# A change to a kernel

A Trainium2 kernel in raw Bass. Each change is traced through the code before it is run; then its result is given, and at the end why.

## The inputs

From the reference program:

~~~python
D_MODEL = 1024
BATCH = 1
SEQ = 128
DEPTH = 2
DEC_BATCH = 1
DEC_SEQ = 256
PAST_LEN = 128
GRID_W = 64
N_MIXERS = 2
EPS = 1e-6
N_MOD = 9
D_FF = 2816
FFN_RES = 0.5
D_RNN = 1280
RG_BLOCKS = 10
RG_BLOCK = D_RNN // RG_BLOCKS
CONV_W = 4
CONV_PAD_L = (CONV_W - 1) // 2
RG_C = 8.0
GLA_HEADS = 4
GLA_QK = D_MODEL // 2
GLA_V = D_MODEL
GLA_DK = GLA_QK // GLA_HEADS
GLA_DV = GLA_V // GLA_HEADS
GLA_RANK = 16
GLA_TAU = 16.0
GLA_CHUNK = 32
GLA_IN = 2 * GLA_QK + 2 * GLA_V + 2 * GLA_RANK
kernel_name = "hybrid_rglru_gla_diffusion_step"
~~~

The reference program's inputs, by name, type and shape:

~~~text
x_prompt: float32 [1, 128, 1024]
x_sample: float32 [1, 256, 1024]
c: float32 [1, 1024]
state_rglru: float32 [1, 1, 2, 1280]
state_gla: float32 [1, 1, 2, 4, 128, 256]
c_ctx: float32 [1024]
ada_w: float32 [2, 1024, 9216]
ada_b: float32 [2, 9216]
norm_g: float32 [2, 3, 1024]
ffn_w_in: float32 [2, 2, 1024, 5632]
ffn_w_out: float32 [2, 2, 2816, 1024]
rg_w_in: float32 [1, 1024, 2560]
rg_conv_w: float32 [1, 4, 1280]
rg_conv_b: float32 [1, 1280]
rg_w_a: float32 [1, 2, 10, 128, 128]
rg_b_a: float32 [1, 2, 1280]
rg_w_i: float32 [1, 2, 10, 128, 128]
rg_b_i: float32 [1, 2, 1280]
rg_lambda: float32 [1, 2, 1280]
rg_w_out: float32 [1, 1280, 1024]
gla_w_in: float32 [1, 1024, 3104]
gla_w_g2: float32 [1, 2, 16, 512]
gla_b_g: float32 [1, 2, 512]
gla_norm: float32 [1, 1024]
gla_w_out: float32 [1, 1024, 1024]
final_norm: float32 [1024]
~~~

## The kernel

This version passes the check below. Parts that the changes do not touch are left out, as marked.

~~~python
from contextlib import ExitStack
import numpy as np
import concourse.bass as bass
from concourse import mybir
F32 = mybir.dt.float32
F32R = mybir.dt.float32r
U8 = mybir.dt.uint8
ACT = mybir.ActivationFunctionType
ALU = mybir.AluOpType
P = 128
D = 1024
DC = D // P
TP, TS = 128, 256
T = TP + TS
# ... lines 15 to 21 left out
DR = 1280
RC = DR // P
CW = 4
HEADS = 4
DV = 256
RANK = 16
TAU = 16.0
QSCALE = float(P) ** -0.5
NT = T // P
LEVELS = [64, 32, 16, 8, 4, 2, 1]
NLEV = len(LEVELS)
RG_SEQ = [("x", 0), ("x", 1), ("x", 2), ("x", 3), ("x", 4), ("x", 5), ("g", 0), ("b", 0), ("g", 2), ("x", 6),
          ("b", 1), ("g", 3), ("x", 7), ("b", 2), ("g", 4), ("b", 3), ("x", 8), ("b", 4), ("g", 5), ("x", 9),
# ... lines 35 to 40 stand in the diff
X_AFTER_CONV = {4: 1, 5: 2, 6: 5, 7: 6, 8: 7, 9: 8}
B_BANK = [2, 3, 2, 3, 2, 3, 0, 2, 3, 1]
B_AFTER_CONV = {0: 3, 1: 4, 6: 9, 9: 10}
B_AFTER_GELU = {2: 1, 3: 2, 4: 3, 5: 4, 7: 5, 8: 6}
def gates_of(m):
    return (m, m + 1) if m in GATE_PAIRS else (m,)
def block_of(m):
    return RG_AT["g", m] if ("g", m) in RG_AT else RG_AT["g", m - 1]
RING = 4
KH = FC // 2
WMAX = KH * P
PHASES = [("ffn_in0", 2 * FC, DC * P), ("ffn_out0", 2 * DC, WMAX), ("rg", len(RG_SEQ), DC * P),
          ("rg_out", DC, RC * P),
          ("ffn_in1", 2 * FC, DC * P), ("ffn_out1", 2 * DC, WMAX),
          ("ffn_in2", 2 * FC, DC * P), ("ffn_out2", 2 * DC, WMAX),
          ("gla_qk", DC, DC * P), ("gla_v", DC, DC * P), ("gla_r", DC, DC * P), ("gla_out", DC, DC * P),
          ("ffn_in3", 2 * FC, DC * P), ("ffn_out3", 2 * DC, WMAX)]
BASE, WIDTH, COUNT = {}, [], {}
for _name, _n, _w in PHASES:
    assert _n % RING == 0
# ... lines 61 to 66 stand in the diff
ADA_TURN = [6, 4, 4]
ADA_LAST = [2, 4, 4]
ADA_IN = [ADA_TURNS * ADA_TURN[f] + ADA_LAST[f] for f in range(3)]
ADA_OUT = 2 * DC
ADA_OUT_AT = [0, 0, 1, 1, 1, 2, 1, 1, 1, 2, 1, 1, 1, 1, 1, 1]
assert sum(ADA_OUT_AT) == ADA_OUT
assert ADA_START + sum(ADA_IN) + 3 * ADA_OUT == 2 * ADA_PER_LAYER
ADA_RING = 2
SMALL = {}
_at = 0
for _name, _w in [("c", 2 * DC), ("ada_b", 2 * ADA_PER_LAYER), ("norm_g", 6 * DC), ("final_g", DC),
                  ("conv_w", RC * CW), ("conv_b", RC), ("gate_b", 4 * RC), ("lam", 2 * RC), ("h0", 2 * RC),
# ... lines 79 to 82 left out
def build(nc, d):
# ... lines 84 to 86 left out
    def sem(name):
        return ctx.enter_context(nc.semaphore(name))
    with ctx:
        x = sb("x", [P, DC, T])
        raw = sb("raw", [P, RING, WMAX])
        w_hi_sb = sb("w_hi_sb", [P, RING, WMAX], F32R)
        w_lo_sb = sb("w_lo_sb", [P, RING, WMAX], F32R)
# ... lines 94 to 103 left out
        rgc = sb("rgc", [P, 12, 2 * RC])
        rg_state = sb("rg_state", [P, 2, RC])
# ... lines 106 to 125 left out
        gate = sb("gate", [P, RC, T], F32, rg_scope)
        y32 = sb("y32", [P, RC, T], F32, rg_scope)
# ... lines 128 to 133 left out
        y_hi = sb("y_hi", [P, RC, T], F32R, rgy_scope)
        y_lo = sb("y_lo", [P, RC, T], F32R, rgy_scope)
# ... lines 136 to 167 left out
        at = 4 * DV
        bl = extra[:, at:at + 4 * HEADS].rearrange("p (h j) -> p h j", h=HEADS)
        ebl = extra[:, at + 4 * HEADS:at + 6 * HEADS].rearrange("p (h j) -> p h j", h=HEADS)
        at += 6 * HEADS
        zT = extra[0:2 * RANK, at:at + T]
# ... lines 173 to 177 left out
        bank = [ctx.enter_context(nc.psum_tensor(f"bank{i}", [P, 512], F32)) for i in range(4)]
# ... lines 179 to 212 left out
        w_loaded = [sem(f"w_loaded{s}") for s in range(RING)]
        w_hi = sem("w_hi")
        w_split = sem("w_split")
        w_used = sem("w_used")
# ... lines 217 to 249 left out
        conv_done = sem("conv_done")
        xchi_ready = sem("xchi_ready")
        xc_ready = sem("xc_ready")
        gate_done = sem("gate_done")
        tanh_a = sem("tanh_a")
        tanh_i = sem("tanh_i")
        gate_read = sem("gate_read")
        rg_root = sem("rg_root")
        rg_p = sem("rg_p")
        rg_q = sem("rg_q")
        rg_u = sem("rg_u")
        rg_first = sem("rg_first")
# ... lines 262 to 271 stand in the diff
        z_copied = sem("z_copied")
        zz_done = sem("zz_done")
        sp_ready = sem("sp_ready")
        neg_b_ready = sem("neg_b_ready")
        zz_drained = sem("zz_drained")
        b_ready = sem("b_ready")
        v_copied = sem("v_copied")
        d_ready = sem("d_ready")
        d_by_dve = sem("d_by_dve")
        e_ready = sem("e_ready")
        qkt_ready = sem("qkt_ready")
        s_done = sem("s_done")
# ... lines 284 to 323 left out
        STAGE_BEFORE = [None, "ffn_out0", "rg_out", "ffn_out1", "ffn_out2", "gla_out", "ffn_out3"]
# ... lines 325 to 364 left out
        def _(sp):
            def load_block(src, i, b):
                s = b % RING
                sp.dma_start(raw[:, s, 0:src.shape[2]],
                             src[bass.ds(RING * i + b, 1)].rearrange("a p k -> p (a k)")).then_inc(w_loaded[s], 16)
            def phase(name, src):
                base = BASE[name]
                start = 0 if base else 2
                with sp.Fori(start, COUNT[name] // RING) as i:
                    for b in range(RING):
                        sp.wait_ge(w_split, RING * i + (base + b - RING + 1))
                        load_block(src, i, b)
# ... lines 377 to 391 left out
            sp.wait_ge(w_split, 1)
            load_block(d["ffn_in"][0], 0, RING)
            sp.dma_start(extra[:, :], d["c_row"].to_broadcast([P, 2 * D])).then_inc(crow_loaded, 16)
            for b in range(RING + 1, 2 * RING):
                sp.wait_ge(w_split, b - RING + 1)
# ... lines 397 to 399 left out
            for n, (kind, m) in enumerate(RG_SEQ):
                s, g = n % RING, len(gates_of(m))
                sp.wait_ge(w_split, BASE["rg"] + n - RING + 1)
                if kind == "g":
                    sp.dma_start(raw[:, s, 0:g * 4 * P].rearrange("p (a k) -> p a k", a=g),
                                 d["rg_gates"][m:m + g].rearrange("a p k -> p a k")).then_inc(w_loaded[s], 16)
                else:
                    sp.dma_start(raw[:, s, 0:DC * P], d["rg_in"][2 * m + (kind == "b")]).then_inc(w_loaded[s], 16)
            phase("rg_out", d["rg_out"])
# ... lines 409 to 424 left out
        def _(pool):
# ... lines 426 to 433 left out
                with pool.Fori(0, n // ADA_RING) as i:
                    for b in range(ADA_RING):
                        pool.wait_ge(ada_used, ADA_RING * i + (first + b - ADA_RING + 1))
                        pool.wait_ge(consts, 1)
                        pool.dma_start(ada_raw[:, b, :],
                                       d["ada_w"][bass.ds(ADA_RING * i + (first + b), 1)].rearrange("a p k -> p (a k)")
                                       ).then_inc(ada_loaded[b], 16)
            def ada_load(n):
                pool.wait_ge(ada_used, n - ADA_RING + 1)
                pool.dma_start(ada_raw[:, n % ADA_RING, :], d["ada_w"][n]).then_inc(ada_loaded[n % ADA_RING], 16)
            def low_y(m):
# ... lines 445 to 450 stand in the diff
                n_ada += ADA_IN[f]
                if f == 0:
                    pool.wait_ge(w_used, BASE["ffn_out0"])
                    pool.dma_start(mask_in, d["masks"]).then_inc(masks_loaded, 16)
                for n in range(n_ada, n_ada + ADA_OUT):
# ... lines 456 to 462 stand in the diff
                for l, s in enumerate(LEVELS):
                    n = hd * NLEV + l
                    if of_dve(n):
                        continue
                    if n >= 4:
                        pn = n - 4
                        pool.wait_ge(s_done, pn // NLEV * (NLEV + 1) + pn % NLEV + 2)
                    f, b, eq, ek, ref_f, ref_b = halves(hd, s, n)
                    nc.gpsimd.tensor_tensor(eq[:, :, 1, :], f[:, :, 1, :], ref_f, ALU.subtract)
                    nc.gpsimd.tensor_tensor(eq[:, :, 0, :], b[:, :, 0, :], ref_b, ALU.subtract)
                    nc.gpsimd.tensor_tensor(ek[:, :, 0, :], ref_f, f[:, :, 0, :], ALU.subtract)
                    nc.gpsimd.tensor_tensor(ek[:, :, 1, :], ref_b, b[:, :, 1, :], ALU.subtract).then_inc(d_ready, 1)
        @block.tensor
        def _(pe):
            def tile(out, slot, ks, hi, lo, start, stop, at=0):
                for j, k in enumerate(ks):
                    w = slice((at + j) * P, (at + j + 1) * P)
                    pe.matmul(out, w_hi_sb[:, slot, w], hi[k], start=start and j == 0, stop=False)
                    pe.matmul(out, w_hi_sb[:, slot, w], lo[k], start=False, stop=False)
                    last = pe.matmul(out, w_lo_sb[:, slot, w], hi[k], start=False,
# ... lines 483 to 486 left out
            y_chunks = ([y_hi[:, k, :] for k in range(RC)], [y_lo[:, k, :] for k in range(RC)])
# ... lines 488 to 530 left out
            def arriving(base, ks, chunks, hi_ready, ready, n0, early=5, bank=bank, together=RING):
                for b in range(together):
                    pe.wait_ge(w_split, base + b + 1)
                for k in range(early):
                    w = slice(k * P, (k + 1) * P)
                    pe.wait_ge(hi_ready, n0 + k + 1)
                    if k == 0 and hi_ready is hhi_ready:
                        pe.wait_ge(h_prompt, n0 // DC + 1)
                    for b in range(together):
                        pe.matmul(bank[b][:, 0:T], w_hi_sb[:, b, w], chunks[0][k], start=k == 0, stop=False)
                        pe.matmul(bank[b][:, 0:T], w_lo_sb[:, b, w], chunks[0][k], start=False, stop=False)
                    pe.wait_ge(ready, n0 + k + 1)
                    for b in range(together):
                        pe.matmul(bank[b][:, 0:T], w_hi_sb[:, b, w], chunks[1][k], start=False, stop=False)
                pe.wait_ge(ready, n0 + len(ks))
                for b in range(together):
                    tile(bank[b][:, 0:T], b, ks[early:], *chunks, False, True, early).then_inc(w_used, 1)
                for b in range(together, RING):
                    pe.wait_ge(w_split, base + b + 1)
                    tile(bank[b][:, 0:T], b, ks, *chunks, True, True).then_inc(w_used, 1)
            def one_tile_blocks(name, chunks, ks, hi_ready, ready, n0, early=5, together=RING):
                base, n = BASE[name], COUNT[name]
                if base:
                    pe.wait_ge(drained, base)
                    arriving(base, ks, chunks, hi_ready, ready, n0, early, bank, together)
                else:
                    first_tiles()
                with pe.Fori(1, n // RING) as i:
                    for b in range(RING):
                        pe.wait_ge(drained, RING * i + (base + b - RING + 1))
                        pe.wait_ge(w_split, RING * i + (base + b + 1))
                        tile(bank[b][:, 0:T], b, ks, *chunks, True, True).then_inc(w_used, 1)
            def mod_row(k):
# ... lines 564 to 568 left out
                for j in range(DC):
                    for g in range(4):
                        cols = slice(32 * g, 32 * g + 32)
# ... lines 572 to 574 left out
            def first_tiles():
                def part(k, tiles):
                    w = slice(k * P, (k + 1) * P)
                    pe.wait_ge(hhi_ready, k + 1)
                    for b in tiles:
                        if k == 0:
                            pe.wait_ge(w_split, b + 1)
                        pe.matmul(bank[b][:, 0:T], w_hi_sb[:, b, w], h_chunks[0][k], start=k == 0, stop=False)
                        pe.matmul(bank[b][:, 0:T], w_lo_sb[:, b, w], h_chunks[0][k], start=False, stop=False)
                    pe.wait_ge(h_ready, k + 1)
                    for b in tiles:
                        last = pe.matmul(bank[b][:, 0:T], w_hi_sb[:, b, w], h_chunks[1][k], start=False, stop=k == DC - 1)
                        if k == DC - 1:
                            last.then_inc(w_used, 1)
# ... lines 589 to 610 left out
                pe.wait_ge(w_split, RING)
                tile(bank[fourth][:, 0:T], fourth, range(3), *h_chunks, True, False)
                part(DC - 1, three)
                tile(bank[fourth][:, 0:T], fourth, range(3, DC), *h_chunks, False, True, 3).then_inc(w_used, 1)
            def ffn_out(f):
                base, n = BASE[f"ffn_out{f}"], COUNT[f"ffn_out{f}"]
                with pe.Fori(0, n // RING) as i:
                    for b in range(RING):
# ... lines 619 to 623 left out
                        pe.wait_ge(w_split, RING * i + (base + b + 1))
                        tile(bank[t][:, 0:T], b, range(KH * half, KH * half + KH), *a_chunks,
                             half == 0, half == 1).then_inc(w_used, 1)
# ... lines 627 to 634 left out
            base = BASE["rg"]
            pe.wait_ge(drained, base)
            arriving(base, range(DC), h_chunks, hhi_ready, h_ready, DC, DC - 1, bank, RING - 1)
            def gate_tiles(mm):
                n = block_of(mm)
                pe.wait_ge(w_split, BASE["rg"] + n + 1)
                pe.wait_ge(xc_ready, mm + 1)
                at = 4 * (mm - RG_SEQ[n][1])
                for t, out in enumerate((6, 7, 4, 5)):
# ... lines 644 to 647 left out
                    last = tile(bank[out][:, 0:T], n % RING, [0], [xc_hi[:, mm % 3, :]], [xc_lo[:, mm % 3, :]],
                                True, True, at + t)
                    if t == 3 and mm == gates_of(RG_SEQ[n][1])[-1]:
                        last.then_inc(w_used, 1)
                    else:
                        last.then_inc(gate_done, 1)
            for n, (kind, m) in enumerate(RG_SEQ):
                if n < RING:
                    continue
                if (kind, m) in HALF_AHEAD_OF:
                    gate_tiles(HALF_AHEAD_OF[kind, m])
                pe.wait_ge(w_split, base + n + 1)
                if kind == "g":
                    for mm in gates_of(m):
                        if mm not in HALF_AHEAD_OF.values():
                            gate_tiles(mm)
                    continue
                if kind == "x":
                    out = X_BANK[m]
                    pe.wait_ge(conv_done, X_AFTER_CONV[m])
                else:
                    out = B_BANK[m]
                    if m in B_AFTER_CONV:
                        pe.wait_ge(conv_done, B_AFTER_CONV[m])
                    else:
# ... lines 673 to 681 stand in the diff
                tile(bank[b - RING][:, 0:T], b % RING, range(RC), *y_chunks, True, True).then_inc(w_used, 1)
            ffn(1, 2)
            ffn(2, 3)
            norm(4)
            base = BASE["gla_qk"]
            pe.wait_ge(drained, base)
            arriving(base, range(DC), h_chunks, hhi_ready, h_ready, DC * 4, DC - 1, bank, RING - 1)
            for k in range(DC):
                w = slice(2 * RANK * k, 2 * RANK * k + P)
                pe.matmul(bank[4][:, 0:T], wz_hi[:, w], h_hi[:, k, :], start=k == 0, stop=False)
                pe.matmul(bank[4][:, 0:T], wz_hi[:, w], h_lo[:, k, :], start=False, stop=False)
                last = pe.matmul(bank[4][:, 0:T], wz_lo[:, w], h_hi[:, k, :], start=False, stop=k == DC - 1)
            last.then_inc(z_done, 1)
            for b in range(RING, DC):
                pe.wait_ge(drained, base + b - RING + 1)
                pe.wait_ge(w_split, base + b + 1)
                tile(bank[b % RING][:, 0:T], b % RING, range(DC), *h_chunks, True, True).then_inc(w_used, 1)
# ... lines 699 to 701 left out
                for u in ZZ_AT[b - RING]:
                    hd, dr = u // 2, u % 2
                    if u >= 4:
                        pe.wait_ge(zz_drained, u - 3)
                    pe.matmul(bank[4 + u % 4][:, 0:T], wg2[:, dr, hd * P:(hd + 1) * P], zT, start=True,
                              stop=True).then_inc(zz_done, 1)
            def value_part(b, t):
                base = BASE["gla_v"]
                if t == 0:
                    pe.wait_ge(w_split, base + b + 1)
# ... lines 712 to 714 left out
                tok = slice(t * P, (t + 1) * P)
                if b == 0 and t == NT - 1:
                    pe.wait_ge(zz_drained, 2 * HEADS)
                for half in range(2):
                    out = bank[V_BANKS[2 * t + half]][:, :]
                    c = slice(512 * half, 512 * half + 512)
                    pe.matmul(out, h_hi[:, b, tok], w_hi_sb[:, s, c], start=b == 0, stop=False)
                    pe.matmul(out, h_hi[:, b, tok], w_lo_sb[:, s, c], start=False, stop=False)
                    last = pe.matmul(out, h_lo[:, b, tok], w_hi_sb[:, s, c], start=False, stop=b == DC - 1)
                if t == NT - 1:
                    last.then_inc(w_used, 1)
            def r_part(b, half):
                if half == 0:
# ... lines 728 to 731 left out
                    pe.wait_ge(w_split, BASE["gla_r"] + b + 1)
                ks = range(DC // 2 * half, DC // 2 * half + DC // 2)
                last = tile(bank[b % 2][:, 0:T], b % RING, ks, *h_chunks, half == 0, half == 1, ks[0])
                if half:
                    last.then_inc(w_used, 1)
            def level(n):
# ... lines 738 to 747 left out
                for t in range(NT):
                    tok = slice(t * P, (t + 1) * P)
# ... lines 750 to 771 left out
            def outputs(hd):
                pe.wait_ge(st_ready, hd + 1)
                pe.wait_ge(q_ready, hd + 1)
                pe.wait_ge(s_drained, (hd + 1) * (NLEV + 1))
                if hd:
                    pe.wait_ge(o_copied, hd)
                for c in range(2):
                    vc = slice(hd * DV + c * P, hd * DV + (c + 1) * P)
                    cs = slice(c * P, (c + 1) * P)
                    for t in range(NT):
                        tok = slice(t * P, (t + 1) * P)
                        out = bank[6 + c][:, tok]
                        last = pe.matmul(out, vt[:, t, vc], score_buf[hd % 3][:, tok], start=True, stop=t == 0)
                        if t:
                            stok = slice((t - 1) * P, t * P)
                            sf = s0[:, hd, 0, cs] if t == 1 else mst[:, 0, cs]
                            sbk = s0[:, hd, 1, cs] if t == 2 else mst[:, 1, cs]
                            pe.matmul(out, sf, qfb[:, 0, stok], start=False, stop=False)
                            last = pe.matmul(out, sbk, qfb[:, 1, stok], start=False, stop=True)
                last.then_inc(o_done, 1)
            def output_sums(hd, r_blocks):
# ... lines 793 to 795 left out
                for t in range(NT):
                    tok = slice(t * P, (t + 1) * P)
# ... lines 798 to 812 left out
            for s in range(2 * DC):
# ... lines 814 to 833 left out
                if s in OUT_AT:
                    outputs(OUT_AT.index(s))
# ... lines 836 to 839 left out
            base = BASE["gla_out"]
# ... lines 841 to 844 left out
            for b in range(RING - 1):
                pe.wait_ge(w_split, base + b + 1)
            for k in range(DC):
                if k == 4:
                    spread(HEADS - 1)
                w = slice(k * P, (k + 1) * P)
                pe.wait_ge(oghi, k + 1)
                for b in range(RING - 1):
                    out = bank[GLA_OUT_BANK[b]][:, 0:T]
                    pe.matmul(out, w_hi_sb[:, b, w], og_chunks[0][k], start=k == 0, stop=False)
                    pe.matmul(out, w_lo_sb[:, b, w], og_chunks[0][k], start=False, stop=False)
                pe.wait_ge(og_ready, k + 1)
                for b in range(RING - 1):
                    last = pe.matmul(bank[GLA_OUT_BANK[b]][:, 0:T], w_hi_sb[:, b, w], og_chunks[1][k], start=False,
                                     stop=k == DC - 1)
                    if k == DC - 1:
                        last.then_inc(w_used, 1)
            pe.wait_ge(r_copied, DC)
            for b in range(RING - 1, DC):
                pe.wait_ge(w_split, base + b + 1)
                if b >= RING:
                    pe.wait_ge(drained, base + b - RING + 1)
                tile(bank[GLA_OUT_BANK[b % RING]][:, 0:T], b % RING, range(DC), *og_chunks, True, True).then_inc(w_used, 1)
            ffn(3, 5)
            norm(6)
        @block.scalar
        def _(act):
            A = nc.scalar.activation
            seq = Seq(act, act_seq)
# ... lines 874 to 879 stand in the diff
                w = WIDTH[n]
                A(w_hi_sb[:, s, 0:w], raw[:, s, 0:w], ACT.Copy).then_inc(w_hi, 1)
            def ahead(n):
                if n + RING < BLOCKS:
                    hi_of(n + RING)
            def norm_stats(q):
                nc.scalar.preload_act_table_set("sqrt_and_others")
                act.wait_ge(x_sample, q)
                A(sq_last[:, TP:T], x[:, DC - 1, TP:T], ACT.Square).then_inc(sq_sample, 1)
                act.wait_ge(x_ready, DC * q)
                A(sq_last[:, 0:TP], x[:, DC - 1, 0:TP], ACT.Square).then_inc(sq_ready, 1)
# ... lines 891 to 946 left out
            def norm_apply(q, tables):
# ... lines 948 to 950 left out
                for m in range(DC):
                    high_h(q, m)
                    if m == LATE:
                        ahead(BASE[STAGE_BEFORE[q]] + COUNT[STAGE_BEFORE[q]] - 1)
# ... lines 955 to 957 left out
            def ffn_in(f):
                base = BASE[f"ffn_in{f}"]
                def turn(i, first=FC - 2):
                    off = 0 if i is None else i
                    for p in range(2):
                        pp = first + p if i is None else p
                        act.wait_ge(w_used, off * RING + (base + 2 * pp + 1))
# ... lines 965 to 973 left out
                        act.wait_ge(drained, off * RING + (base + 2 * pp + 2))
# ... lines 975 to 991 left out
            def only_weights(name, q=None, per=1):
                for b in range(COUNT[name] - 1):
                    ahead(BASE[name] + b)
# ... lines 995 to 1023 left out
            def key_factors(hd):
# ... lines 1025 to 1029 left out
                for j, (t, dr) in enumerate(((0, 0), (0, 1), (1, 0), (2, 1))):
                    last = A(kbar[:, j, :], bcum[:, hd, dr, t * P:(t + 1) * P], ACT.Exp, bias=bl[:, hd, j:j + 1],
# ... lines 1032 to 1041 left out
            def r_gate(b):
                act.wait_ge(w_used, BASE["gla_r"] + b + 1)
# ... lines 1044 to 1061 left out
            base = BASE["rg"]
            act.wait_ge(rgc_ready, 4)
            def centre_tap(m):
                act.wait_ge(w_used, base + RG_AT["x", m] + 1)
# ... lines 1066 to 1069 left out
            def high_xc(m):
                act.wait_ge(conv_done, m + 1)
                if m == 3:
                    act.wait_ge(gate_done, GATES_BEFORE[1])
                elif m > 3:
                    act.wait_ge(w_used, base + block_of(m - 3) + 1)
                A(xc_hi[:, m % 3, :], xc[:, m % 4, :], ACT.Copy).then_inc(xchi_ready, 1)
            def gates(m):
                n = block_of(m)
                a, s = a_slot[m % 4], s_slot[m % 4]
                col = [slice(dr * RC + m, dr * RC + m + 1) for dr in range(2)]
                for dr in range(2):
# ... lines 1082 to 1094 stand in the diff
                        act.wait_ge(rg_kept, m - 3)
                    A(a[:, dr, :], bank[6 + dr][:, 0:T], ACT.Exp, bias=rgc[:, 2, col[dr]],
# ... lines 1097 to 1102 stand in the diff
            def gelu(m):
                act.wait_ge(w_used, base + RG_AT["b", m] + 1)
                A(gate[:, m, :], bank[B_BANK[m]][:, 0:T], ACT.Gelu_apprx_tanh).then_inc(gelu_ready, 1)
            def high_y(m):
                act.wait_ge(rg_yc, m + 1)
                A(y_hi[:, m, :], y32[:, m, :], ACT.Copy).then_inc(rg_yhi, 1)
            centre_tap(0)
            ahead(base + 0)
            centre_tap(1)
            high_xc(0)
            centre_tap(2)
            ahead(base + 1)
# ... lines 1115 to 1153 left out
            high_y(0)
# ... lines 1155 to 1167 left out
            high_y(1)
# ... lines 1169 to 1181 left out
            high_y(2)
            gates(7)
            ahead(base + 23)
            nc.scalar.preload_act_table_set("sqrt_and_others")
            root(6)
            ahead(base + 24)
            ahead(base + 25)
            root(7)
            nc.scalar.preload_act_table_set("exp_and_others")
            gates(8)
            ahead(base + 26)
# ... lines 1193 to 1208 stand in the diff
            high_y(9)
            act.wait_ge(rg_kept, RC)
            act.dma_start(d["rg_state"], rg_state[:, :, :]).then_inc(state_out, 16)
            only_weights("rg_out", 2, 1)
            norm(2, "silu_and_others")
            ffn_in(1)
            only_weights("ffn_out1", 3, 2)
            norm(3, "silu_and_others")
            ffn_in(2)
            only_weights("ffn_out2", 4, 2)
            norm(4, "natural_log_exp_and_others")
            act.dma_start(wg2[:, :, :], d["wg2"]).then_inc(wg2_loaded, 16)
            for b in range(RING):
                ahead(BASE["gla_qk"] + b)
            act.wait_ge(z_done, 1)
            A(zT, bank[4][0:2 * RANK, 0:T], ACT.Copy).then_inc(z_copied, 1)
            for b in range(RING, DC):
                n = BASE["gla_qk"] + b
                act.wait_ge(w_used, n + 1)
# ... lines 1228 to 1251 left out
            for s in range(2 * DC):
# ... lines 1253 to 1264 left out
                if s == 2 * DC - 1:
# ... lines 1266 to 1273 left out
                    ahead(BASE["gla_v"] + s)
                    break
                ahead(BASE["gla_v"] + s)
                if s == DC - 1:
                    act.wait_ge(w_used, BASE["gla_r"])
# ... lines 1279 to 1288 left out
            for m in (6, 7):
                high_og(m)
            only_weights("gla_out", 5, 1)
            norm(5, "silu_and_others")
            ffn_in(3)
            only_weights("ffn_out3", 6, 2)
            norm_stats(6)
        @block.vector
        def _(dve):
            V = nc.vector
            seq = Seq(dve, dve_seq)
            def lo_of(n, i=None):
# ... lines 1301 to 1307 stand in the diff
                if n + RING < BLOCKS:
                    lo_of(n + RING)
            def take_mods(j0, j1, n, src=None):
                dve.wait_ge(ada_used, n)
                bias = ada_b[:, j0:j1].rearrange("p (j a) -> p j a", a=1).to_broadcast([P, j1 - j0, 2])
                out = mod_all[:, j0:j1, :]
                seq.step(V.tensor_tensor(out, out if src is None else src, bias, ALU.add))
            def ada_block(w, out, n, done, before):
                if before is not None:
                    dve.wait_ge(done, before)
                V.tensor_tensor_reduce(wide[:, :], w, crow[:, 0, :], 1.0, 0.0, ALU.mult, ALU.add,
                                       accum_out=out[:, 0:1]).then_inc(ada_half, 1)
# ... lines 1320 to 1322 left out
            def ada_at(first, b, i=None, per=0):
                n = first + b
                s = n % ADA_RING
                off = 0 if i is None else per * i
                dve.wait_ge(ada_loaded[s], (0 if i is None else i * (16 * per // ADA_RING))
                            + 16 * ((n - ADA_START) // ADA_RING + 1))
                ada_block(ada_raw[:, s, :], mod_all[:, n, :] if i is None else mod_turn[:, b, :],
                          off + (n - ADA_START), ada_used, off + n)
# ... lines 1331 to 1354 left out
            def norm_apply(q):
# ... lines 1356 to 1362 left out
                for m in range(DC):
# ... lines 1364 to 1366 left out
                    if m == LATE:
                        ahead(BASE[STAGE_BEFORE[q]] + COUNT[STAGE_BEFORE[q]] - 1)
# ... lines 1369 to 1382 left out
            def low(q, m):
# ... lines 1384 to 1387 left out
                for t0, n, g in GROUPS:
                    shift = mod[:, layer, 3 * j * DC + m, g:g + 1]
                    last = V.scalar_tensor_tensor(col_major(h_lo[:, m, t0:t0 + n], q, n),
                                                  row_major(tmp_a[:, m % 2, t0:t0 + n], q, n), shift,
                                                  col_major(h_hi[:, m, t0:t0 + n].bitcast(F32), q, n),
                                                  ALU.add, ALU.subtract)
# ... lines 1394 to 1403 left out
            def first_low(k):
# ... lines 1405 to 1414 left out
                V.tensor_tensor(h_lo[:, k, :], tmp_a[:, k % 2, :], h_hi[:, k, :].bitcast(F32),
                                ALU.subtract).then_inc(h_ready, 1)
            def first_phase():
# ... lines 1418 to 1420 left out
                V.sem_inc(y_sample, 1)
                V.sem_inc(h_prompt, 1)
# ... lines 1423 to 1449 left out
                V.sem_inc(ada_used, ADA_START)
            def ffn_in(f, ada=None):
                base = BASE[f"ffn_in{f}"]
# ... lines 1453 to 1464 left out
                def pair(i, p):
                    off = 0 if i is None else i
# ... lines 1467 to 1474 left out
                    dve.wait_ge(silu_ready, off * 4 + (FC * f + pp + 1))
                    dve.wait_ge(w_used, off * 2 * RING + (base + 2 * pp + 2))
                    dve.wait_ge(w_split, off * 2 * RING + min(base + 2 * pp + RING + 1, BLOCKS))
# ... lines 1478 to 1485 left out
                    dve.wait_ge(ahi_ready, off * 4 + (FC * f + pp + 1))
                    at = slice(pp, pp + 1) if i is None else bass.ds(i * 4 + p, 1)
                    lo, hi = (b[:, at, :].rearrange("p a t -> p (a t)") for b in (a_lo, a_hi))
                    V.tensor_tensor(lo, tmp_a[:, two, :], hi.bitcast(F32), ALU.subtract).then_inc(a_ready, 1)
# ... lines 1490 to 1492 left out
                if ada is not None:
                    V.sem_inc(turn_taken, 1)
# ... lines 1495 to 1515 left out
            def ffn_out(f, ada=None):
                base = BASE[f"ffn_out{f}"]
                for b in range(2 * DC):
# ... lines 1519 to 1523 left out
                    if b % 2:
                        m = b // 2
                        dve.wait_ge(w_used, base + b + 1)
# ... lines 1527 to 1529 left out
                        V.sem_inc(drained, 2)
# ... lines 1531 to 1534 left out
            def mixer_out(name, layer, q, norm_q, banks):
                base = BASE[name]
                for b in range(DC):
                    dve.wait_ge(w_used, base + b + 1)
                    update_x(b, q, banks[b % len(banks)], lambda m, g: mod[:, layer, 5 * DC + m, g:g + 1])
                    n_x[0] += 1
                    dve.wait_ge(x_ready, n_x[0])
                    V.sem_inc(drained, 1)
                    if b < DC - 1:
                        ahead(base + b)
                    if 0 < b < DC - 1:
                        add_square(norm_q, b)
            def rg_constants():
# ... lines 1548 to 1550 left out
                seq.step(V.tensor_tensor(wz_lo[:, :], wz, wz_hi[:, :].bitcast(F32), ALU.subtract))
                dve.wait_ge(rgc_ready, 3)
                seq.step(V.tensor_scalar(rgc[:, 9, :], rgc[:, 7, :], -1.0, None, ALU.add))
                seq.step(V.tensor_tensor(rgc[:, 9, :], rgc[:, 6, :], rgc[:, 9, :], ALU.subtract))
# ... lines 1555 to 1575 left out
            base = BASE["rg"]
            taken = Seq(dve, conv_step)
            def taps(m):
# ... lines 1579 to 1581 left out
                for k in (0, 2, 3):
                    s = k - 1
                    w = conv_w[:, m, k:k + 1]
                    to, fr = (slice(1, P), slice(0, P - 1)) if s < 0 else (slice(0, P - s), slice(s, P))
                    V.scalar_tensor_tensor(out3[:, :, to], ps3[:, :, fr], w, out3[:, :, to], ALU.mult, ALU.add)
                    to = slice(2 * P, 2 * P + 1) if s < 0 else slice(2 * P - s, 2 * P)
                    fr = slice(2 * P - 1, 2 * P) if s < 0 else slice(2 * P, 2 * P + s)
# ... lines 1589 to 1593 left out
            def low_xc(m):
                dve.wait_ge(xchi_ready, m + 1)
                V.tensor_tensor(xc_lo[:, m % 3, :], xc[:, m % 4, :], xc_hi[:, m % 3, :].bitcast(F32),
                                ALU.subtract).then_inc(xc_ready, 1)
# ... lines 1598 to 1620 left out
                dve.wait_ge(rg_first, m + 1)
                V.memset(a[:, TP:TP + T:T - 1], 0.0).then_inc(rg_cut, 1)
            def scans(m):
                u, a, s = u_slot[m % 3], a_slot[m % 4], s_slot[m % 4]
                dve.wait_ge(rg_cut, m + 1)
                for dr in range(2):
                    t = slice(None, None, -1) if dr else slice(None)
                    V.tensor_tensor_scan(s[:, dr, t], a[:, dr, t], u[:, dr, t], h0[:, 1, m:m + 1] if dr else 0.0,
                                         ALU.mult, ALU.add).then_inc(rg_scanned, 1)
            def both_ways(m):
                s = s_slot[m % 4]
                dve.wait_ge(rg_scanned, 2 * m + 2)
# ... lines 1633 to 1638 stand in the diff
                V.tensor_tensor(y32[:, m, :], a_slot[m % 4][:, 0, :], gate[:, m, :], ALU.mult).then_inc(rg_yc, 1)
            taps(0)
            ahead(base + 0)
            taps(1)
            low_xc(0)
            ahead(base + 1)
            ahead(base + 2)
            low_xc(1)
            taps(2)
            gated(0)
            ahead(base + 3)
            taps(3)
# ... lines 1651 to 1673 left out
            both_ways(0)
# ... lines 1675 to 1679 left out
            outputs(0)
# ... lines 1681 to 1686 left out
            both_ways(1)
            ahead(base + 14)
            outputs(1)
# ... lines 1690 to 1698 left out
            both_ways(2)
            ahead(base + 17)
            outputs(2)
# ... lines 1702 to 1713 left out
            both_ways(3)
# ... lines 1715 to 1719 left out
            outputs(3)
# ... lines 1721 to 1726 left out
            both_ways(4)
            ahead(base + 23)
            outputs(4)
# ... lines 1730 to 1733 left out
            both_ways(5)
# ... lines 1735 to 1741 left out
            outputs(5)
# ... lines 1743 to 1745 left out
            from_state(7)
            cut(7)
            both_ways(6)
            ahead(base + 27)
            scans(7)
            coefficient(8)
            driven(8)
            from_state(8)
            coefficient(9)
            driven(9)
            both_ways(7)
# ... lines 1757 to 1772 stand in the diff
                take_mods(n_ada, n_ada + ADA_IN[f], n_ada + ADA_IN[f])
                n_ada += ADA_IN[f]
                make_gain(f + 2)
                if f == 1:
                    make_halfgate(1)
                ffn_out(f, n_ada)
                norm(f + 2, n_ada, ADA_OUT)
                n_ada += ADA_OUT
            dve.wait_ge(consts, 4)
            V.tensor_scalar(spare[:, 0:DC], gla_b.rearrange("p d h -> p (d h)"), -1.0, None,
                            ALU.mult).then_inc(neg_b_ready, 1)
            def take_qk(b):
                dve.wait_ge(w_used, BASE["gla_qk"] + b + 1)
                V.tensor_scalar(qk[:, b // 2, b % 2, :], bank[b % RING][:, 0:T], 1.0 if b % 2 else QSCALE, None,
                                ALU.mult).then_inc(drained, 1)
            for b in range(RING):
                take_qk(b)
                ahead(BASE["gla_qk"] + b)
            for b in range(RING, DC):
                ahead(BASE["gla_qk"] + b)
                for u0 in ZZ_AT[b - RING][::2]:
                    hd = u0 // 2
                    made = seq.value()
                    for dr in range(2):
                        dve.wait_ge(zz_drained, u0 + dr + 1)
                        dve.wait_ge(sp_ready, u0 + dr + 1)
                        lg = zz_neg[:, u0 + dr, :]
                        seq.mark(V.scalar_tensor_tensor(lg, lg, -1.0, zz_tmp[(u0 + dr) % 4], ALU.mult, ALU.subtract))
                    for dr in range(2):
                        dve.wait_ge(dve_seq, made + dr + 1)
                        back = slice(None, None, -1) if dr else slice(None)
                        V.tensor_tensor_scan(bcum[:, hd, dr, back], reset[:, :], zz_neg[:, u0 + dr, back],
                                             0.0, ALU.mult, ALU.add).then_inc(b_ready, 1)
            dve.wait_ge(b_ready, 2 * HEADS)
            for j, (dr, t) in enumerate(((0, P - 1), (1, 0), (0, 2 * P - 1), (1, 2 * P))):
                last = V.tensor_scalar(bl[:, :, j], bcum[:, :, dr, t], 1.0 / TAU, None, ALU.mult)
# ... lines 1809 to 1824 left out
            def differences(n):
# ... lines 1826 to 1830 left out
                V.tensor_tensor(eq[:, :, 1, :], f[:, :, 1, :], ref_f, ALU.subtract)
                V.tensor_tensor(eq[:, :, 0, :], b[:, :, 0, :], ref_b, ALU.subtract)
                V.tensor_tensor(ek[:, :, 0, :], ref_f, f[:, :, 0, :], ALU.subtract)
                V.tensor_tensor(ek[:, :, 1, :], ref_b, b[:, :, 1, :], ALU.subtract).then_inc(d_by_dve, 1)
# ... lines 1835 to 1847 left out
            def take_values(j):
                dve.wait_ge(w_used, BASE["gla_r"])
# ... lines 1850 to 1870 left out
            def low_og(hd):
                for m in (2 * hd, 2 * hd + 1):
                    dve.wait_ge(oghi, m + 1)
                    V.tensor_tensor(og_lo[:, m, :], sr[:, m, :], og_hi[:, m, :].bitcast(F32),
                                    ALU.subtract).then_inc(og_ready, 1)
# ... lines 1876 to 1878 left out
            for s in range(2 * DC):
# ... lines 1880 to 1908 left out
                ahead(BASE["gla_v"] + s)
# ... lines 1910 to 1922 left out
            ahead(BASE["gla_v"] + 2 * DC - 1)
# ... lines 1924 to 1926 left out
            V.sem_inc(drained, 2 * DC)
            mixer_out("gla_out", 1, 4, 5, GLA_OUT_BANK)
# ... lines 1929 to 1932 left out
def lay_out(i):
# ... lines 1934 to 1957 left out
    w = m_tiles(i["rg_w_in"][0]).reshape(2, RC, P, DC * P)
    o["rg_in"] = c_(np.stack([w[1], w[0]], axis=1).reshape(2 * RC, P, DC * P))
    g = np.stack([i["rg_w_a"][0], i["rg_w_i"][0]])
    o["rg_gates"] = c_(g.transpose(2, 3, 0, 1, 4).reshape(RC, P, 4 * P))
    o["rg_out"] = m_tiles(i["rg_w_out"][0])
# ... lines 1963 to 1970 left out
    for dr in range(2):
        g2[dr * RANK:(dr + 1) * RANK, dr] = i["gla_w_g2"][0, dr]
# ... lines 1973 to 1984 left out
def kernel(**inputs):
# ... lines 1986 to 1989 left out
    d = {k: nc.dram_tensor(f"in_{k}", v.shape, mybir.dt.from_np(v.dtype), kind="ExternalInput").ap()
         for k, v in arrays.items()}
    outs = {"y": (P, DC, T), "rg_state": (P, 2, RC), "gla_state": (HEADS, P, 2, DV)}
    for k, s in outs.items():
        d[k] = nc.dram_tensor(f"out_{k}", s, F32, kind="ExternalOutput").ap()
# ... lines 1995 to 1997 left out
    rg = r["out_rg_state"].transpose(1, 2, 0).reshape(1, 1, 2, DR)
    gla = r["out_gla_state"].transpose(2, 0, 1, 3).reshape(1, 1, 2, HEADS, P, DV)
    c_ = np.ascontiguousarray
    return c_(y[None, :TP]), c_(y[None, TP:]), c_(rg), c_(gla)
~~~

## The check

Each version is built for the chip and then run in the instruction-level simulator with its race detector on. The run must end, and the outputs must be finite and agree with the reference within bounds. A version can fail by a data race, a semaphore race, a deadlock, NaN or inf, wrong values, a read of memory that it has not written, or a refusal by the build. The simulator fills memory that was never written with NaN and refuses most reads of bytes that still belong to an earlier tile.

## Change 1, to the kernel above

~~~diff
--- before.py
+++ after.py
@@ -35,6 +35,8 @@
           ("g", 6), ("b", 5), ("b", 6), ("b", 7), ("g", 7), ("b", 8), ("b", 9), ("g", 8)]
 RG_AT = {item: n for n, item in enumerate(RG_SEQ)}
 HALF_AHEAD_OF = {("x", 5): 0, ("b", 9): 8}
+RG_OUT_BANK = [6, 7, 4, 5]
+Y_PAIRED, POOL_Y = 5, 6
 GATE_PAIRS = (0, 8)
 GATES_BEFORE = [0, 4, 7, 10, 13, 16, 19, 22, 25, 29]
 X_BANK = [0, 1, 2, 3, 0, 1, 0, 1, 0, 1]
@@ -61,6 +63,7 @@
     BASE[_name], COUNT[_name] = len(WIDTH), _n
     WIDTH += [_w] * _n if _name != "rg" else [DC * P if k != "g" else 4 * P * len(gates_of(m)) for k, m in RG_SEQ]
 BLOCKS = len(WIDTH)
+CAST = [BASE["rg"] + n for n in (8, 12, 14, 15, 16, 17, 18, 19)]
 ADA_PER_LAYER = N_MOD * DC
 ADA_START = 2 * DC
 ADA_TURNS = (FC - 2) // 4
@@ -262,10 +265,12 @@
         rg_cut = sem("rg_cut")
         rg_scanned = sem("rg_scanned")
         rg_kept = sem("rg_kept")
+        w_cast = [sem(f"w_cast{s}") for s in range(RING)]
         rg_sum = sem("rg_sum")
         rg_yc = sem("rg_yc")
         rg_yhi = sem("rg_yhi")
         rg_yready = sem("rg_yready")
+        rg_ytail = sem("rg_ytail")
         rgc_ready = sem("rgc_ready")
         gelu_ready = sem("gelu_ready")
         z_done = sem("z_done")
@@ -445,6 +450,18 @@
                 pool.wait_ge(rg_yhi, m + 1)
                 nc.gpsimd.tensor_tensor(y_lo[:, m, :], y32[:, m, :], y_hi[:, m, :].bitcast(F32),
                                         ALU.subtract).then_inc(rg_yready, 1)
+            def cast_block(at):
+                s, n = at % RING, at - BASE["rg"]
+                kind, m = RG_SEQ[n]
+                pool.wait_ge(w_used, at - RING + 1)
+                w = w_hi_sb[:, s, 0:WIDTH[at]]
+                if kind == "g":
+                    g = len(gates_of(m))
+                    w = w.rearrange("p (a k) -> p a k", a=g)
+                    src = d["rg_gates"][m:m + g].rearrange("a p k -> p a k")
+                else:
+                    src = d["rg_in"][2 * m + (kind == "b")]
+                pool.dma_start(w, src).then_inc(w_cast[s], 16)
             n_ada = ADA_START
             for f in (0, 1, 2):
                 ada_run(n_ada, ADA_IN[f])
@@ -456,7 +473,9 @@
                     ada_load(n)
                 n_ada += ADA_OUT
                 if f == 0:
-                    for m in range(RC):
+                    for n in CAST:
+                        cast_block(n)
+                    for m in range(POOL_Y):
                         low_y(m)
             for hd in range(HEADS):
                 pool.wait_ge(b_ready, 2 * hd + 2)
@@ -673,9 +692,32 @@
                         pe.wait_ge(gelu_ready, B_AFTER_GELU[m])
                 tile(bank[out][:, 0:T], n % RING, range(DC), *h_chunks, True, True).then_inc(w_used, 1)
             base = BASE["rg_out"]
+            def y_step(k, tiles):
+                w = slice(k * P, (k + 1) * P)
+                pe.wait_ge(rg_yhi, k + 1)
+                for b in tiles:
+                    out = bank[RG_OUT_BANK[b]][:, 0:T]
+                    pe.matmul(out, w_hi_sb[:, b, w], y_chunks[0][k], start=k == 0, stop=False)
+                    pe.matmul(out, w_lo_sb[:, b, w], y_chunks[0][k], start=False, stop=False)
+                if k < POOL_Y:
+                    pe.wait_ge(rg_yready, k + 1)
+                else:
+                    pe.wait_ge(rg_ytail, k - POOL_Y + 1)
+                for b in tiles:
+                    last = pe.matmul(bank[RG_OUT_BANK[b]][:, 0:T], w_hi_sb[:, b, w], y_chunks[1][k], start=False,
+                                     stop=k == RC - 1)
+                    if k == RC - 1:
+                        last.then_inc(w_used, 1)
+            pe.wait_ge(w_split, base + 2)
             pe.wait_ge(gate_read, 4 * RC)
+            for k in range(Y_PAIRED):
+                y_step(k, (0, 1))
+            pe.wait_ge(w_split, base + RING)
             pe.wait_ge(rg_p, RC)
-            arriving(base, range(RC), y_chunks, rg_yhi, rg_yready, 0, RC - 2, bank[4:8])
+            for k in range(Y_PAIRED):
+                y_step(k, (2, 3))
+            for k in range(Y_PAIRED, RC):
+                y_step(k, range(RING))
             pe.wait_ge(gelu_ready, RC)
             for b in range(RING, DC):
                 pe.wait_ge(w_split, base + b + 1)
@@ -874,6 +916,9 @@
             def hi_of(n, i=None, per=0):
                 s = n % RING
                 off = 0 if i is None else i
+                if n in CAST:
+                    act.sem_inc(w_hi, 1)
+                    return
                 act.wait_ge(w_loaded[s], off * 16 + 16 * (n // RING + 1))
                 if i is not None or n >= RING:
                     act.wait_ge(w_used, off * RING + (n - RING + 1))
@@ -1082,13 +1127,16 @@
                     act.wait_ge(gate_done, GATES_BEFORE[m] + dr + 1)
                     A(bank[6 + dr][:, 0:T], bank[6 + dr][:, 0:T], ACT.Tanh, bias=rgc[:, 0, col[dr]],
                       scale=0.5).then_inc(tanh_a, 1)
-                for dr in range(2):
+                def input_gate(dr):
                     if dr == 1 and m == gates_of(RG_SEQ[n][1])[-1]:
                         act.wait_ge(w_used, base + n + 1)
                     else:
                         act.wait_ge(gate_done, GATES_BEFORE[m] + 3 + dr)
                     A(bank[4 + dr][:, 0:T], bank[4 + dr][:, 0:T], ACT.Tanh, bias=rgc[:, 1, col[dr]],
                       scale=0.5).then_inc(tanh_i, 1)
+                for dr in range(2):
+                    if m < RC - 1:
+                        input_gate(dr)
                     act.wait_ge(tanh_a, 2 * m + dr + 1)
                     if m >= 4:
                         act.wait_ge(rg_yc, m - 3)
@@ -1097,6 +1145,9 @@
                       scale=rgc[:, 2, col[dr]]).then_inc(gate_read, 1)
                     A(s[:, dr, :], bank[6 + dr][:, 0:T], ACT.Tanh, bias=rgc[:, 4, col[dr]],
                       scale=rgc[:, 4, col[dr]]).then_inc(gate_read, 1)
+                if m == RC - 1:
+                    input_gate(0)
+                    input_gate(1)
             def root(m):
                 act.wait_ge(gate_read, 4 * m + 4)
                 A(s_slot[m % 4], s_slot[m % 4], ACT.Sqrt, scale=0.25).then_inc(rg_root, 1)
@@ -1193,16 +1244,16 @@
             gates(9)
             ahead(base + 27)
             high_y(3)
+            high_y(4)
             nc.scalar.preload_act_table_set("sqrt_and_others")
             root(8)
             root(9)
+            high_y(5)
             nc.scalar.preload_act_table_set("gelu_apprx_tanh_and_others")
             gelu(6)
-            high_y(4)
             gelu(7)
             gelu(8)
             gelu(9)
-            high_y(5)
             high_y(6)
             high_y(7)
             high_y(8)
@@ -1301,7 +1352,11 @@
                 s = n % RING
                 off = 0 if i is None else i
                 w = WIDTH[n]
-                dve.wait_ge(w_hi, off * 2 * RING + (n + 1))
+                if n in CAST:
+                    dve.wait_ge(w_loaded[s], 16 * (n // RING + 1))
+                    dve.wait_ge(w_cast[s], 16 * len([c for c in CAST if c <= n and c % RING == s]))
+                else:
+                    dve.wait_ge(w_hi, off * 2 * RING + (n + 1))
                 V.tensor_tensor(w_lo_sb[:, s, 0:w], raw[:, s, 0:w], w_hi_sb[:, s, 0:w].bitcast(F32),
                                 ALU.subtract).then_inc(w_split, 1)
             def ahead(n):
@@ -1633,6 +1688,10 @@
                 V.tensor_tensor(a_slot[m % 4][:, 0, :], s[:, 0, :], s[:, 1, :], ALU.add).then_inc(rg_sum, 1)
                 ends = s.rearrange("p d t -> p (d t)")[:, TP - 1:T + 1:T + 1 - TP]
                 V.tensor_copy(rg_state[:, :, m], ends).then_inc(rg_kept, 1)
+            def low_y_tail(m):
+                dve.wait_ge(rg_yhi, m + 1)
+                V.tensor_tensor(y_lo[:, m, :], y32[:, m, :], y_hi[:, m, :].bitcast(F32),
+                                ALU.subtract).then_inc(rg_ytail, 1)
             def outputs(m):
                 dve.wait_ge(rg_sum, m + 1)
                 dve.wait_ge(gelu_ready, m + 1)
@@ -1757,16 +1816,20 @@
             cut(8)
             from_state(9)
             outputs(6)
+            outputs(7)
             scans(8)
+            low_y_tail(6)
             cut(9)
+            both_ways(8)
+            outputs(8)
+            low_y_tail(7)
             scans(9)
-            both_ways(8)
-            outputs(7)
+            low_y_tail(8)
             both_ways(9)
-            outputs(8)
             outputs(9)
+            low_y_tail(9)
             V.sem_inc(drained, len(RG_SEQ))
-            mixer_out("rg_out", 0, 1, 2, [4, 5, 6, 7, 0, 1, 2, 3])
+            mixer_out("rg_out", 0, 1, 2, RG_OUT_BANK + [0, 1, 2, 3])
             norm(2)
             for f in (1, 2):
                 ffn_in(f, n_ada)
~~~

### Trace

1. The diff, in order.
- Constants: `RG_OUT_BANK = [6, 7, 4, 5]`, `Y_PAIRED, POOL_Y = 5, 6`, and `CAST`, eight blocks of phase "rg".
- Semaphores: `w_cast[0..3]` and `rg_ytail`.
- Pool: `cast_block` issues a DMA from DRAM fp32 straight into `w_hi_sb`. `low_y` now covers m = 0..5.
- PE: `y_step` replaces `arriving` for rg_out, with pairs of tiles on banks 6, 7 and then 4, 5.
- ACT: `hi_of` of a cast block is only `act.sem_inc(w_hi, 1)`. `gates(9)` does its input gates last. `high_y(4)` and `high_y(5)` move up.
- DVE: `lo_of` waits on `w_loaded` and `w_cast` for cast blocks. `low_y_tail(6..9)` is added, the last scans and outputs are reordered, and `mixer_out` gets the new bank list.

2. Is the cast DMA legal? The source is fp32 and the destination float32r. The Trainium skill's DMA page says a float32r destination always casts and that casting needs the GpSimd queue; `pool.dma_start` is that queue. Partitions come from dim 0 on the SBUF side. For n = 8, g2 has g = 1, so the width is 512 and `w` becomes [128, 1, 512], matching the source. No cast item is a gate pair (g0 is n = 6, g8 is n = 27). Legal.

3. Slots of the casts. Every phase count is asserted to be a multiple of 4, so s = n % 4: 8→0, 12→0, 14→2, 15→3, 16→0, 17→1, 18→2, 19→3. The waits in `lo_of` are 16 × the rank in the slot: blocks 8, 12, 16 need 16, 32, 48 on `w_cast[0]`; 14 and 18 need 16, 32; 15 and 19 need 16, 32; 17 needs 16. Can two DMAs in flight share one semaphore? Block 12 is issued after `pool.wait_ge(w_used, at - RING + 1)`, base+9, so block 8 was consumed. PE used block 8 after `w_split`, which DVE raised after its `w_cast[0]` wait. Each slot has one DMA in flight.

4. Overwrite of `w_hi_sb[:, s]`: the earlier readers are PE matmuls and DVE's subtract for block at-4. PE's increment for at-4 follows both. `w_lo_sb` lost ACT's `w_used` wait on its path, but DVE's `w_cast` wait carries Pool's `w_used` wait. `raw` was covered through `w_hi`; `lo_of` now has `dve.wait_ge(w_loaded[s], 16 * (n // RING + 1))`. The next load of `raw` waits for `w_split`, and ACT does not read this block. These accesses are ordered.

5. `w_hi` count. Ordinary blocks still wait for n+1, so the early return must supply one increment per cast block, and it does. For block 20 the target is base+21; blocks 0..19 give base+20, and only block 20's Copy gives the last. Can an increment come too early? A bare `sem_inc` is a sequencer action, and the Trainium skill's PSUM page warns that such an increment does not wait for an earlier engine instruction. The boundaries are 7 then 8, 11 then 12, and 13 then 14. For 13: `w_hi` is base+13 before its Copy ends, and block 14's `sem_inc` could make base+14, which is `lo_of(13)`'s target. That is harmful only if no ACT wait between the two calls implies that Copy(13) finished. `gates` contains `act.wait_ge(tanh_a, ...)` on ACT's own result, and `high_xc` waits for `conv_done`, which follows an earlier `centre_tap`; on the strict FIFO ACT engine either can cover a previous Copy. The ACT lines that hold these `ahead` calls (1115 to 1181 in part) are left out. No printed line shows an unprotected adjacency; this remains open.

6. Does Pool reach the casts? It runs `ada_run` and the f = 0 `ada_load`s first, whose consumers are the first FFN and the following norm, before phase rg. The casts wait only for `w_used` of blocks 4, 8, 10..15. Gate tiles for these need `xc_ready` from ACT and DVE, and neither needs `rg_yready`. `low_y(0)` after block 19's cast waits for `w_used` base+16 at most. DVE progress for blocks up to 19 does not need `y_lo`. No cycle appears.

7. ACT order. `high_y(4)` needs `rg_yc` 5 from `outputs(4)`, and `high_y(5)` needs 6. `gates(9)` already waited for `rg_yc` ≥ 6, so both are met. `input_gate(0)` at m = 9 waits for `gate_done` 32, `input_gate(1)` for `w_used` base+28. PE issues tiles 6, 7, 4, 5 for m = 9 without needing ACT's late gates. `tanh_i` still rises in order, to 20.

8. PE rg_out. Tiles 0 and 1 write banks 6 and 7 after `gate_read` ≥ 40. The last increments on it are `gates(9)`'s Exp and Tanh reads of bank 6 and 7, so those reads are done. ACT's deferred tanh then works in banks 4 and 5, different banks. Tiles 2 and 3 write those after `rg_p` ≥ 10, the same wait that covered them before. Weights: `w_split` base+2, then base+4, precede the reads.

9. `y_step` by hand. k = 0..4 run for (0, 1), then (2, 3), then k = 5..9 for all four. Start is at k = 0 in each bank, stop and `w_used` at k = 9, b = 0..3 in order, which matches `mixer_out`'s w_used waits with banks 6, 7, 4, 5. Groups lie in separate banks, so no `has_written` clearing crosses. For k = 5 the wait is `rg_yready` 6 = POOL_Y; for k = 6 it is `rg_ytail` 1; for k = 9 it is 4. Totals agree: 6 and 4.

10. DVE tail. `outputs(7)` needs `rg_sum` 8 (`both_ways(7)` is earlier) and `gelu_ready` 8; ACT's gelus wait only for PE. `low_y_tail(6)` needs `rg_yhi` 7, which needs `outputs(6)`, issued. `both_ways(8)` waits for `rg_scanned` 18, and only scans up to 8 have been issued, so it is exact. `low_y_tail(7)` follows `outputs(7)`, `low_y_tail(8)` follows `outputs(8)`, and `low_y_tail(9)` follows `outputs(9)`. Is a slot overwritten early? `scans(9)` uses a and s slot 1 and u slot 0; `both_ways(8)` writes a slot 0. They are disjoint. y_lo[6..9] is written by DVE alone, after `rg_yhi`, so `y32` is complete as well.

11. Numerics: `w_lo` is raw minus the value actually stored in `w_hi_sb`, so a rounding difference of the DMA cast is compensated.

12. Weighing. Counts, banks and the tail order close. The riskiest new access is the DMA into `w_hi_sb`, closed by `pool.wait_ge(w_used, at - RING + 1)` and `dve.wait_ge(w_cast[s], ...)`. The remaining doubt is the bare `sem_inc(w_hi, 1)` behind an unfinished Copy, which would be a semaphore race; the deciding ACT lines are absent. The forecast is a pass, with that reservation.

Verdict before the run: it passes the check (chance of passing: 60 in 100).

### Result

The version failed with a semaphore race.

~~~text
SemaphoreRace: Activation (I-5690) increments semaphore 120:w_hi from 68 to 69 and is not ordered after DVE (I-7627)'s wait for it >= 66, which can be met by Activation (I-5679) (incremented it to 66) and also by this update: on hardware the wait may pass after either.
~~~

## Trying a fix

Step 5 found this fault. With `BASE["rg"]` = 60, block 68's bare `act.sem_inc(w_hi, 1)` takes 68 to 69, while `lo_of(65)` waits for 66 from its Copy. The repair tried here waits until the earlier `w_hi` increments have landed, keeping all counts.

~~~diff
--- before.py
+++ after.py
@@ -918,4 +918,5 @@
                 off = 0 if i is None else i
                 if n in CAST:
+                    act.wait_ge(w_hi, n)
                     act.sem_inc(w_hi, 1)
                     return
~~~

Blocks 0 to n-1 supply exactly n increments, all from ACT, so the wait for n orders each bare increment after every Copy counted by an earlier DVE wait. It waits only on work already issued and adds no cycle. Targets such as base+21 for block 20 stay unchanged. The remaining risk is a second fault that the first hid, in the casts, the DVE tail or left-out lines; a pass is more likely than not. Chance of passing: 80 in 100.

The patched version passed the check.

The run confirms that `act.wait_ge(w_hi, n)` cures the race and that no second fault hid behind it; the patched version was not run on a chip. The repair need not have taken this form: ordering each bare increment after the DVE waits still pending would also have removed the race. That all the earlier `w_hi` increments come from ACT rests partly on lines left out; the printed ones do, and the message's step from 68 to 69 at block 68 fits that count. ACT gives up issuing past an unfinished Copy at blocks 68 and 72. Before 75 to 79 only a bare increment precedes, so those five waits add little. All eight casts stay. The diff adds no other bare increment. No run tested the other hunks alone.

## Why change 1 failed

The rule comes from the Trainium skill's PSUM page: a bare sequencer increment does not wait for earlier engine work, so without a wait or an explicit drain that covers that work before it, it is no completion signal. An increment that a wait did not count is safe if it is ordered after that wait or after the increments that it counted. Before the change the printed `hi_of` put each increment on its Copy, in ACT's FIFO order. Whether Copy 65 can still be unfinished on a chip depends on ACT lines not printed.

The trace in hindsight. Step 5 named the right hazard, and its test was sound: an ACT wait that proves the Copy before a cast block finished would, by FIFO order, cover every older Copy too. It listed the boundary 7 then 8, which is the one that failed, but worked only 13 then 14, and closed with "No printed line shows an unprotected adjacency".

That sentence turned missing evidence into comfort. The printed `hi_of` has no wait before the bare increment, so the order had to come from some line outside it, and none was found. A wait on `tanh_a` or `conv_done` covers only Copies up to the latest ACT instruction that it traces back to, through DVE's own earlier waits too, and the step placed neither between blocks 67 and 68.

Step 12 then forecast a pass although the hazard was still open. The slot, bank and tail counts of steps 3, 8, 9 and 10 hold on recount.

To carry over. When an increment attached to an engine instruction is replaced by a bare `sem_inc` on the same semaphore, find for each place the line that orders it after every earlier wait still possibly pending, or after the increments which that wait counts. If no such line is found, count the hazard as present.
